# A change to a kernel

A Trainium2 kernel in Tile. Each change is traced through the code before it is run; then its result is given, and at the end why.

## The inputs

From the reference program:

~~~python
D_MODEL = 1024
BATCH = 1
SEQ = 512
DEPTH = 1
EPS = 1e-6
NEG_INF = -1e30
FORCE_SCORE = 1e4
N_BRANCH = 3
GMLP_WIDTH = 1024
GMLP_GROUPS = 4
GMLP_GROUP_DIM = GMLP_WIDTH // GMLP_GROUPS
GMLP_CHUNK = 128
NSA_HEADS = 16
NSA_KV_GROUPS = 4
NSA_HEAD_DIM = 64
NSA_HPG = NSA_HEADS // NSA_KV_GROUPS
NSA_Q_WIDTH = NSA_HEADS * NSA_HEAD_DIM
NSA_KV_WIDTH = NSA_KV_GROUPS * NSA_HEAD_DIM
CMP_BLOCK = 32
CMP_STRIDE = 16
CMP_HIDDEN = 256
SEL_BLOCK = 64
SEL_TOP_N = 16
WINDOW = 512
NSA_Q_CHUNK = 64
RNN_WIDTH = 1024
RNN_HEADS = 16
RNN_HEAD_DIM = RNN_WIDTH // RNN_HEADS
CONV_WIDTH = 4
LRU_C = 8.0
D_FF = -(-8 * D_MODEL // (3 * 256)) * 256
IN_SPLITS = (GMLP_WIDTH, GMLP_WIDTH, NSA_Q_WIDTH, 6 * NSA_KV_WIDTH, N_BRANCH * NSA_HEADS, RNN_WIDTH, RNN_WIDTH, N_BRANCH * D_MODEL)
D_IN = sum(IN_SPLITS)
kernel_name = "hybrid_gmlp_nsa_rglru_block"
~~~

The reference program's inputs, by name, type and shape:

~~~text
x: float32 [1, 512, 1024]
g_pre_mix: float32 [1, 1024]
g_post_mix: float32 [1, 1024]
g_pre_ffn: float32 [1, 1024]
g_post_ffn: float32 [1, 1024]
w_in: float32 [1, 1024, 9776]
gmlp_ln_g: float32 [1, 1024]
gmlp_ln_b: float32 [1, 1024]
gmlp_ws: float32 [1, 4, 128, 128]
gmlp_bs: float32 [1, 4, 128]
nsa_pe_k: float32 [1, 32, 64]
nsa_pe_v: float32 [1, 32, 64]
nsa_wk1: float32 [1, 2048, 256]
nsa_wk2: float32 [1, 256, 64]
nsa_wv1: float32 [1, 2048, 256]
nsa_wv2: float32 [1, 256, 64]
rnn_conv_w: float32 [1, 4, 1024]
rnn_conv_b: float32 [1, 1024]
rnn_wa: float32 [1, 16, 64, 64]
rnn_ba: float32 [1, 1024]
rnn_wx: float32 [1, 16, 64, 64]
rnn_bx: float32 [1, 1024]
rnn_lam: float32 [1, 1024]
w_br_a: float32 [1, 1024, 1024]
w_br_b: float32 [1, 1024, 1024]
w_br_c: float32 [1, 1024, 1024]
w_o: float32 [1, 1024, 1024]
w_ffn_in: float32 [1, 1024, 5632]
w_ffn_out: float32 [1, 2816, 1024]
~~~

## The kernel

This version passes the check below. Parts that the changes do not touch are left out, as marked.

~~~python
from contextlib import ExitStack
import concourse.bass as bass
import concourse.tile as tile
from concourse import mybir
from concourse._compat import with_exitstack
import concourse._compat as _compat
def _quiet(msg, *args, **kwargs):
    pass
_compat.warn_once_per_call_stack = _quiet
_compat.log.warn_once_per_call_stack = _quiet
try:
    import concourse.bass as _b
    _b.log.warn_once_per_call_stack = _quiet
except Exception:
    pass
F32 = mybir.dt.float32
F32R = mybir.dt.float32r
I32 = mybir.dt.int32
AF = mybir.ActivationFunctionType
OP = mybir.AluOpType
PSUM = bass.MemoryType.PSUM
S = 512
D = 1024
NK = 8
G = 4
NCMP = 31
NFF = 22
EPS = 1e-6
GELU_K = 0.044715
GELU_C = 0.7978845608028654
V_PRE, V_POST, V_PREF, V_POSTF, V_LNG, V_LNB = 0, 8, 16, 24, 32, 40
V_CW, V_CB, V_BA, V_BX, V_LAM = 48, 80, 88, 96, 104
NVEC = 112
T_XR, T_U, T_CMP, T_QKV, T_MG = 0, 16, 24, 28, 40
OUT_SHAPE = (S, D)
@with_exitstack
def hybrid_block(ctx: ExitStack, tc: tile.TileContext, A, out):
    nc = tc.nc
    V, SC, GP, PE, SY = nc.vector, nc.scalar, nc.gpsimd, nc.tensor, nc.sync
    const = ctx.enter_context(tc.tile_pool(name="const", bufs=1))
    mid = ctx.enter_context(tc.tile_pool(name="mid", bufs=1))
    stage = ctx.enter_context(tc.tile_pool(name="stage", bufs=2))
    merge = ctx.enter_context(tc.tile_pool(name="merge", bufs=1))
    wts = ctx.enter_context(tc.tile_pool(name="wts", bufs=2))
    big = ctx.enter_context(tc.tile_pool(name="big", bufs=1))
    phase = [None]
    TAGS = {"h": 4, "y": 4, "m": 2}
    PHASES = ({"slab": 3, "wab": 2, "vt": 2, "xc": 1, "tg": 2}, {"q": 2, "k": 1, "v": 1, "P": 2, "yb": 2, "mask": 1, "q32": 2, "tg": 1, "pc": 1},
              {"mo": 4, "x": 2, "gb": 1, "f": 1, "fx": 1})
    BANKS = [{"mm": 6, "tr": 2}, {"mm": 2, "sc": 2, "tr": 3, "o": 1}, {"mm": 6, "tr": 2}]
    psum = [None, None, None]
    def next_banks(i):
        if psum[0]:
            psum[0].__exit__(None, None, None)
        psum[0] = tc.tile_pool(name=f"psum{i}", bufs=1, space=PSUM, reuse_waits="tile")
        psum[1:] = psum[0].__enter__(), BANKS[i]
    def next_phase(i):
        if phase[0]:
            phase[0].__exit__(None, None, None)
        phase_pool.clear()
        phase[0] = tc.tile_pool(name=f"phase{i}", bufs=1, reuse_waits="tile")
        pool = phase[0].__enter__()
        for t in PHASES[i]:
            phase_pool[t] = (pool, PHASES[i][t])
    phase_pool = {}
    cnt = [0]
    def nm(s):
        cnt[0] += 1
        return f"{s}_{cnt[0]}"
    def slab(name, dt=F32, tag="slab", shape=(4, S)):
        pool, bufs = (merge if tag == "m" else big, TAGS[tag]) if tag in TAGS else phase_pool[tag]
        return pool.tile([128, *shape], dt, tag=tag, name=nm(name), bufs=bufs)
    def row(name, dt=F32, tag="row"):
        pool, bufs = phase_pool[tag] if tag in phase_pool else (mid, 6)
        return pool.tile([128, S], dt, tag=tag, name=nm(name), bufs=bufs)
    def bank(tag):
        return psum[1].tile([128, S], F32, tag=tag, name=nm(tag), bufs=psum[2][tag])
    class Pair:
        def __init__(self, name, dt=F32, tag="slab"):
            self.t = [slab(name, dt, tag) for _ in range(2)]
        def __getitem__(self, k):
            return self.t[k // 4][:, k % 4, :]
    def f32(ap):
        return ap.bitcast(F32)
    def split(src, hi, lo, lo_eng=None):
        res["hi"] = SC.activation(hi, src, AF.Copy)
        e = lo_eng or V
        if e is GP:
            GP.tensor_sub(lo, src, f32(hi))
        else:
            res["lo"] = V.tensor_sub(lo, src, f32(hi))
    res = {}
    wlist = []
    def w_in(*tiles):
        wlist.extend((A["w_in"][t], None) for t in tiles)
    def w_branch(i, j0=0, j1=8):
        for j in range(j0, j1):
            w_in(T_MG + 8 * i + j)
            wlist.append((A["w_br"][i, j], None))
    wlist += [(A["w_v"][i], None) for i in range(8)]
    w_in(T_CMP, *range(0, 8, 2), *range(1, 8, 2), *range(8, 16, 2), *range(9, 16, 2), T_CMP + 1)
    wlist.append((A["w_gate"], "gate"))
    w_in(T_CMP + 2, T_CMP + 3)
    w_in(T_MG + 16, T_MG + 17)
    for j in range(8):
        wlist.append((A["w_br"][2, j], None))
        if j < 6:
            w_in(T_MG + 18 + j)
    w_in(*range(T_U, T_U + 8), *range(T_QKV, T_QKV + 3))
    wlist += [(A["w_vp"][0, i], None) for i in range(2)]
    FILL = (3, 2, 3, 8)
    fill = []
    for j in range(8):
        fill += [(A["w_in"][T_MG + j], None), (A["w_br"][0, j], None)]
    for g in range(G):
        wlist += fill[:FILL[g]]
        fill = fill[FILL[g]:]
        if g < G - 1:
            w_in(*range(T_QKV + 3 * g + 3, T_QKV + 3 * g + 6))
        if g == 1:
            wlist += [(A["w_vp"][1, i], None) for i in range(2)]
    w_branch(1)
    wlist += [(A["w_o"][k], t) for k, t in enumerate(["h"] * 4 + ["f"] + ["m"] * 2 + [None])]
    HEAD, LAST, LASTV = 2, 2, 2
    WAIT, STEP = (5, 6, 7), (1, 1, 2)
    wlist += [(A["w_fi"][i], None if i < 2 else "h") for i in range(2 * HEAD)]
    wstop = [len(wlist)]
    NS = 9
    NP = NFF // 2 - NS
    wlist += [(A["w_fo"][i], "y" if i < 2 else None) for i in range(NP)]
    wfirst_half = len(wlist)
    wlist += [(A["w_fo"][NFF // 2 + i], "y" if NP - LAST <= i < NP - 2 else None) for i in range(NP)]
    wready = {}
    wnext = [0]
    wfirst = []
    def wload(upto):
        while wnext[0] < min(upto, wstop[0]):
            i = wnext[0]
            ap, tag = wlist[i]
            raw = stage.tile([128, 1024], F32, tag="raw", name=nm("raw"), bufs=2)
            parts = [slice(0, 512), slice(512, 1024)] if i == 0 else [slice(0, 1024)]
            for n, p in enumerate(parts):
                res["ld"] = (SC if i == n == 0 else SY).dma_start(raw[:, p], ap[:, p])
                if i == 0:
                    x_in(n + 1)
            if tag == "gate":
                hi = lo = wts.tile([128, 1024], F32R, tag="hi", name=nm("hi"), bufs=3)
                SC.activation(hi, raw, AF.Copy)
                r, h = (t.rearrange("p (k m) -> p k m", m=128)[:, :, 64:] for t in (raw, hi))
                V.tensor_sub(h, r, f32(h))
                wready[i] = (hi, lo)
                wnext[0] += 1
                continue
            if tag:
                u = slab("u", F32R, tag, (2, 1024))
                hi, lo = u[:, 0], u[:, 1]
            else:
                hi = wts.tile([128, 1024], F32R, tag="hi", name=nm("hi"), bufs=3)
                lo = wts.tile([128, 1024], F32R, tag="lo", name=nm("lo"), bufs=3)
            todo = [(raw[:, p], hi[:, p], lo[:, p], V) for p in parts]
            if i == 0:
                wfirst.extend(todo)
            else:
                split(*todo[0])
            wready[i] = (hi, lo)
            wnext[0] += 1
    wcur = [0]
    def unit():
        i = wcur[0]
        wcur[0] += 1
        wload(i + 3)
        return wready.pop(i)
    def passes(ps, hi, lo, xh, xl, m=128, n0=0, n1=S):
        t = 0
        for k in range(NK):
            for w, x in ((hi, xh), (hi, xl), (lo, xh)):
                res["mm"] = PE.matmul(ps[:m, n0:n1], w[:, k * 128:k * 128 + m], x[k][:, n0:n1], start=(t == 0),
                          stop=(t == 3 * NK - 1))
                t += 1
                if t % 6 == 0 and t < 3 * NK:
                    yield
    def half_passes(ps, hi, lo, i):
        t = 0
        n = slice(256 * i, 256 * i + 256)
        for k in range(NK):
            x = res["A"][i, k // 4]
            for w, l in ((hi, 0), (hi, 1), (lo, 0)):
                res["mm"] = PE.matmul(ps[:, n], w[:, k * 128:k * 128 + 128], x[:, l, k % 4, :], start=(t == 0),
                                      stop=(t == 3 * NK - 1))
                t += 1
                if t % 6 == 0 and t < 3 * NK:
                    yield
    def matrix(ps, xh, xl, m=128):
        hi, lo = unit()
        yield from passes(ps, hi, lo, xh, xl, m)
    next_phase(0)
    next_banks(0)
    def const0(shape, name):
        return phase_pool["slab"][0].tile(shape, F32, name=name, bufs=1)
    xt = Pair("xt", tag="m")
    def x_in(k):
        SY.dma_start(xt[k], A["xT"][:, k, :])
    x_in(0)
    vec = const0([128, NVEC], "vec")
    SY.dma_start(vec, A["vec"])
    wload(1)
    ones = const0([128, 128], "ones")
    V.memset(ones, 1.0)
    warm = const.tile([128, 1], F32, name="warm")
    V.memset(warm, 0.0)
    SC.activation(warm, warm, AF.Exp)
    ident = const.tile([128, 128], F32, name="ident")
    GP.memset(ident, 0.0)
    GP.affine_select(ident, ident, pattern=[[-1, 128]], compare_op=OP.not_equal, fill=1.0,
                     base=0, channel_multiplier=1)
    cmask = const.tile([128, 4, 32], F32, name="cmask")
    GP.memset(cmask, 0.0)
    GP.affine_select(cmask, cmask, pattern=[[128, 4], [-16, 32]], compare_op=OP.is_ge,
                     fill=-1e30, base=-31, channel_multiplier=1)
    V.memset(cmask[:, :, 31:32], -1e30)
    seen = const.tile([128, 1], F32, name="seen")
    GP.memset(seen, 1.0)
    GP.affine_select(seen, seen, pattern=[[0, 1]], compare_op=OP.is_ge, fill=0.0, base=-31,
                     channel_multiplier=1)
    eps = const.tile([128, 1], F32, name="eps")
    V.memset(eps, EPS)
    def rsqrt(dst, src, n, scale, eps):
        a = const.tile([128, 8], F32, tag="rs_a", name=nm("rs_a"), bufs=2)[:, :n]
        ib = const.tile([128, 8], I32, tag="rs_i", name=nm("rs_i"), bufs=2)[:, :n]
        t = const.tile([128, 8], F32, tag="rs_t", name=nm("rs_t"), bufs=2)[:, :n]
        V.tensor_scalar(a, src, scale, eps, op0=OP.mult, op1=OP.add)
        V.tensor_scalar(ib, a.bitcast(I32), 1, None, op0=OP.logical_shift_right)
        V.tensor_scalar(dst.bitcast(I32), ib, -1.0, float(0x5F3759DF), op0=OP.mult, op1=OP.add)
        for _ in range(3):
            V.tensor_mul(t, dst, dst)
            V.scalar_tensor_tensor(t, t, -0.5, a, op0=OP.mult, op1=OP.mult)
            V.scalar_tensor_tensor(dst, t, 1.5, dst, op0=OP.add, op1=OP.mult)
    def spread(ps, col):
        for c in range(4):
            PE.matmul(ps[:, c * 128:(c + 1) * 128], col[:, c:c + 1].to_broadcast([128, 128]), ident,
                      start=True, stop=True)
    pw = bank("mm")
    for _ in range(11):
# ... lines 244 to 246 left out
    def scaled(k):
        g = vec[:, V_PRE + k:V_PRE + k + 1]
        SC.activation(gh[k], xt[k], AF.Copy, scale=g)
        V.scalar_tensor_tensor(gl[k], xt[k], g, f32(gh[k]), op0=OP.mult, op1=OP.subtract)
# ... lines 251 to 266 left out
    ssx = const.tile([128, 4], F32, name="ssx")
    rstd = const.tile([128, 4], F32, name="rstd")
    rmul = const.tile([128, 3, 4], F32, name="rmul")
# ... lines 270 to 329 left out
    def gelu2(x, dst, c=None):
        s = row("gs")
        SC.activation(s, x, AF.Square, scale=GELU_K ** 0.5 if c is None else rmul[:, 0, c:c + 1])
        V.scalar_tensor_tensor(s, s, 1.0, x, op0=OP.add, op1=OP.mult)
        SC.activation(s, s, AF.Tanh, scale=GELU_C if c is None else rmul[:, 1, c:c + 1])
        V.scalar_tensor_tensor(dst, s, 1.0, x, op0=OP.add, op1=OP.mult)
    wab = {}
    def load_wab():
        raw = slab("wabr", shape=(NK, 2, 128))
# ... lines 339 to 353 left out
    def xr_tile(b, c):
# ... lines 355 to 360 left out
        def cw(w):
            return vec[:, V_CW + 8 * w + k:V_CW + 8 * w + k + 1]
# ... lines 363 to 366 left out
        X = [row("x0", F32R), row("x1", F32R)]
# ... lines 368 to 407 left out
    def rec_scan(b):
        r = rec[b]
        for c in range(4):
            k = 4 * b + c
            a, t, ti = (r[n][:, c, :] for n in ("R", "T", "TI"))
            V.scalar_tensor_tensor(t, a, 1.0, t, op0=OP.add, op1=OP.mult)
            V.tensor_mul(t, t, ti)
            yield
            V.tensor_tensor_scan(ti, a, t, 0.0, op0=OP.mult, op1=OP.add)
            yield
    def rg_tile(b, c):
        ps = bank("mm")
        yield from matrix(ps, hh, hl)
        gelu2(ps, rec[b]["GG"][:, c, :])
        rec[b]["gelu"] = c + 1
    def rec_out(b):
        yc["h", b], yc["l", b] = slab("ych", F32R, "y"), slab("ycl", F32R, "y")
        for c in range(4):
            while rec[b].get("gelu", 0) <= c:
                yield
            y = row("yc32")
            V.tensor_mul(y, rec[b]["TI"][:, c, :], rec[b]["GG"][:, c, :])
            split(y, yc["h", b][:, c, :], yc["l", b][:, c, :])
            yield
# ... lines 432 to 446 left out
    def v_half(f):
# ... lines 448 to 450 left out
        def product(c, i, kk, t, hi, lo):
            k = 2 * i + kk
            x, w = ((gh, hi), (gl, hi), (gh, lo))[t]
            res["mm"] = PE.matmul(b[c], x[k][:, c * 128:(c + 1) * 128], w[:, kk * 512:kk * 512 + 512],
                                  start=(k == 0 and t == 0), stop=(k == NK - 1 and t == 2))
        for i in range(4 - LASTV):
            hi, lo = unit()
            if f == 0:
# ... lines 459 to 464 left out
            for c in range(4):
# ... lines 466 to 468 left out
                yield
        us = [unit() for _ in range(LASTV)]
        for c in range(4):
            for i in range(LASTV):
                for kk in range(2):
                    for t in range(3):
                        product(c, 4 - LASTV + i, kk, t, *us[i])
                yield
            gelu2(b[c], gm["v"][c // 2][:, c % 2, f * 512:f * 512 + 512], c)
    def v_norm():
        st = const0([128, 4, 2, 6], "bnst")
        ag = const.tile([128, 4, 2], F32, name="bnag")
        sd = const.tile([128, 2, 4], F32, name="bnsd")
# ... lines 482 to 491 left out
        for c in range(4):
            v = gm["v"][c // 2][:, c % 2, :]
            V.tensor_scalar(v, v, sd[:, 0, c:c + 1], sd[:, 1, c:c + 1], op0=OP.mult, op1=OP.add)
            yield
    sums = tc.dram_tile([NS, 2, 128, 2, 512], F32, name="sums")
    def sums_prep(first):
        r = {}
        for _ in range(first):
            yield
        for s in range(NS + 1):
            if s:
                x = r[s - 1]
                with tc.issue_after(res["lo"].ins):
                    V.tensor_sub(x[:, 1, 0], x[:, 1, 1], x[:, 1, 0])
                V.tensor_add(x[:, 0, 0], x[:, 0, 0], x[:, 1, 0])
                V.tensor_tensor(x[:, :, 1], x[:, :, 1], x[:, 0:1, 0].to_broadcast([128, 2, 512]), op=OP.subtract)
                for i in range(2):
                    SY.dma_start(sums[s - 1, i], x[:, :, i])
            if s < NS:
                x = r[s] = slab("fo", shape=(2, 2, 512))
                for n in range(2):
                    with tc.issue_after(res["ld"].ins):
                        SY.dma_start(x[:, n].rearrange("p a n -> p (a n)"), A["w_fo"][n * (NFF // 2) + NFF // 2 - NS + s])
            yield
            yield
    ya = {}
    def u_tile(j):
# ... lines 519 to 530 left out
        cb = mid.tile([128, 1, 128], F32, tag="cb", name=nm("cb"), bufs=2)
# ... lines 532 to 541 left out
    gates = const.tile([128, 4, 64], F32, name="gates")
    kcb = const.tile([128, G, 64], F32, name="kcb")
    vch = const.tile([128, S], F32R, name="vch")
    vcl = const.tile([128, S], F32R, name="vcl")
# ... lines 546 to 566 left out
    def cmp_tile(i):
# ... lines 568 to 571 left out
        X = comp[kv][:, :, :, 1:33]
# ... lines 573 to 585 left out
    def compress(kv):
# ... lines 587 to 593 left out
        X = comp[kv]
# ... lines 595 to 611 left out
        pb = mid.tile([128, 2, 1], F32, tag="pb", name=nm("pb"), bufs=2)
# ... lines 613 to 651 left out
    at = {}
# ... lines 653 to 656 left out
    def behind(gen):
        for i, _ in enumerate(gen):
            if i == 2 and pending:
                pending.pop(0)()
            yield
    def q_tile(g, p):
        if p == 0:
            at[g] = dict(q=slab("q", F32R, "q"), q32=[None, None])
        Q = at[g]["q"]
# ... lines 666 to 676 left out
    def k_tile(g):
        K = slab("K", F32R, "k", (2, 2, S))
        at[g]["k"] = K
        ps = bank("mm")
        yield from behind(matrix(ps, hh, hl))
        for br in range(2):
            own, other = slice(64 * br, 64 * br + 64), slice(64 - 64 * br, 128 - 64 * br)
            SC.activation(K[own, 0, br, :], ps[own], AF.Copy)
            V.tensor_sub(K[own, 1, br, :], ps[own], f32(K[own, 0, br, :]))
            SY.dma_start(f32(K[other, :, br, :]), f32(K[own, :, br, :]))
        yield
    def v_pair(n):
        us = [unit() for _ in range(2)]
        bs = [bank("mm") for _ in range(2)]
        for c in range(4):
# ... lines 692 to 700 left out
            if c == 1:
                while n == 1 and 1 not in done:
                    yield
                VV = slab("V", F32R, "v", (4, 2, 2, 2, 64))
# ... lines 705 to 711 left out
    def cmp_probs(g):
# ... lines 713 to 720 left out
        P = at[g]["pc"] = row("pc", tag="pc").rearrange("p (a h n) -> p a h n", a=4, h=4)
        P3 = P.rearrange("p a h n -> p (a h) n")
        st = mid.tile([128, 2, 4, 4], F32, tag="pcst", name=nm("pcst"), bufs=2)
# ... lines 724 to 737 left out
    def late(g):
        return 3 if g < G - 1 else 2
    def cmp_values(g):
        P = at[g]["pc"]
# ... lines 742 to 744 left out
        PT = [row("pct", F32R) for _ in range(2)]
# ... lines 746 to 760 left out
    class Unit:
        po = {}
        def __init__(self, g, a, brs):
            self.g, self.a, self.brs, self.n = g, a, brs, 128 * (a + 1)
            self.blocks = [(br, kt) for br in brs for kt in range(a + 1)]
            self.last = (1, a)
            self.pt = {}
        def part(self, j, br):
            o = self.brs.index(br) * self.n
            return self.T[:, j, o:o + self.n]
        def scores(self, j):
            g, a, n, brs = self.g, self.a, self.n, self.brs
            w = len(brs)
            if j == 0:
                self.T = slab("P", tag="P")
                self.st = mid.tile([128, 3, 4, w], F32, tag="ast", name=nm("ast"), bufs=3)
# ... lines 777 to 788 left out
            if j == 3:
# ... lines 790 to 796 left out
                for b, br in enumerate(brs):
                    o = b * n
                    t = self.T[:, own:4, o:o + n]
                    V.tensor_tensor(t, t, st[:, 2, own:4, b:b + 1].to_broadcast([128, 4 - own, n]), op=OP.mult)
        def turn(self, br, kt):
            pt = bank("tr")
            for j in range(4):
                PE.transpose(pt[:, j * 128:(j + 1) * 128], self.part(j, br)[:, kt * 128:(kt + 1) * 128], ident)
            ph, pl = row("ph", F32R), row("pl", F32R)
            split(pt, ph, pl)
            self.pt[br, kt] = ph, pl
# ... lines 808 to 830 left out
    def mask_in():
        mask[0] = slab("mask", tag="mask", shape=(S,))
        GP.memset(mask[0], 0.0)
        GP.affine_select(mask[0][:, 384:], mask[0][:, 384:], pattern=[[-1, 128]], compare_op=OP.is_ge,
                         fill=-1e30, base=0, channel_multiplier=1)
    def attention(fills):
        slot = [0]
        LAG_T, LAG_V, LAG_C, LAG_K = 3, 3, 2, 3
        def steps(g, slots):
            units = [Unit(g, 0, (0, 1)), Unit(g, 1, (0, 1))] + [Unit(g, a, (br,)) for a in range(2, 4) for br in range(2)]
            SQ = [(n, j) for n in range(len(units)) for j in range(4)]
            TQ = [(n, b) for n, u in enumerate(units) for b in u.blocks]
            VQ = list(TQ)
# ... lines 844 to 847 left out
            while SQ or TQ or VQ:
# ... lines 849 to 852 left out
                while room > 0:
# ... lines 854 to 857 left out
                    elif TQ and sdone.get(TQ[0][0], 1e9) + LAG_T <= t and len(TQ) + 3 > len(VQ):
                        n, b = TQ.pop(0)
                        units[n].turn(*b)
                        tslot[n, b] = t
                        if b == units[n].blocks[-1]:
# ... lines 863 to 878 left out
        def cmp_step():
            wait[0] += 1
            if wait[0] % LAG_C == 0:
                next(compressed, None)
        def chain():
            for g in range(G):
                if g:
                    yield from cmp_probs(g)
                while g not in ready:
                    yield
                yield from cmp_values(g)
                cmp_done.add(g)
# ... lines 891 to 910 left out
    def yb_split():
        yb["h"], yb["l"] = Pair("ybh", F32R, "y"), Pair("ybl", F32R, "y")
        for k in range(NK):
            split(yb["y"][k], yb["h"][k], yb["l"][k])
        yield
    mg = {}
    def gate_part(b, j):
        ps = bank("mm")
        yield from matrix(ps, hh, hl)
        if b == "b":
            if j == 0:
                mg["t"] = slab("tg", tag="fx")
            t = mg["t"][:, j % 4, :]
        else:
            t = row("tg", tag="tg")
        mg[b, j] = t
        res["tanh"] = SC.activation(t, ps, AF.Tanh, scale=0.5)
    def branch_part(b, j, y):
        ps = bank("mm")
        yield from matrix(ps, y["h"], y["l"])
        if "m" not in mg:
            mg["m"] = Pair("merged", tag="m")
        t = mg.pop((b, j))
        m = mg["m"][j]
        if b == "c":
            V.scalar_tensor_tensor(m, t, 1.0, ps, op0=OP.add, op1=OP.mult)
        else:
            V.scalar_tensor_tensor(t, t, 1.0, ps, op0=OP.add, op1=OP.mult)
            V.tensor_add(m, m, t)
            if b == "b":
                if j == 0:
                    mg["h"], mg["l"] = Pair("mh", F32R, "mo"), Pair("ml", F32R, "mo")
                split(m, mg["h"][j], mg["l"][j])
    def rows_in():
        gb = slab("gb", tag="gb", shape=(2, D))
        res["gb"] = gb
        SC.dma_start(gb[:, 0], bass.AP(tensor=A["grow"].tensor, offset=A["grow"].offset, ap=[[0, 128], [1, D]]))
        SC.dma_start(gb[:, 1], bass.AP(tensor=A["grow"].tensor, offset=A["grow"].offset + D,
                                       ap=[[0, 128], [1, D]]))
        V.tensor_scalar(gb[:, 0], gb[:, 0], -0.25, None, op0=OP.mult)
        V.tensor_scalar(gb[:, 1], gb[:, 1], -0.5, None, op0=OP.mult)
        xs = [slab("xr", tag="x", shape=(2, D)) for _ in range(2)]
        for i in range(2):
            SC.dma_start(xs[i], A["x"][:, 2 * i:2 * i + 2, :])
        res["x"] = [xs[c // 2][:, c % 2, :] for c in range(4)]
        res["ss"] = const.tile([128, 4, 4], F32, name="ss")
        res["A"] = {(i, f): slab("A", F32R, "y", (2, 4, 256)) for i in range(2) for f in range(2)}
    WO = ((0, 1), (2,), (3,))
# ... lines 959 to 976 left out
    def root2(dst, src, n):
        t = const.tile([128, 3, 2], F32, tag="r2", name=nm("r2"), bufs=2)
        a, root, u = (t[:, i, :n] for i in range(3))
        SC.activation(root, src, AF.Sqrt, scale=1.0 / D, bias=eps)
        V.tensor_scalar(a, src, 1.0 / D, EPS, op0=OP.mult, op1=OP.add)
        V.reciprocal(dst, root)
        V.tensor_mul(u, dst, dst)
        V.tensor_mul(u, u, a)
        V.scalar_tensor_tensor(dst, u, -3.0, dst, op0=OP.add, op1=OP.mult)
    def wo_norm(n):
        b, ss, gb = res["wo", n], res["ss"], res["gb"]
        cs = WO[n]
        c0, m = cs[0], len(cs)
        q = slice(c0, c0 + m)
        y = {}
        for c in cs:
            for f in range(2):
                j = row("junk")
                SC.activation(j, b[c, f], AF.Square, scale=0.5, accum_out=ss[:, f, c:c + 1])
                y[c, f] = row("yg")
                V.tensor_mul(y[c, f], b[c, f], gb[:, 0, f * 512:f * 512 + 512])
        yield 1
        V.tensor_add(ss[:, 0, q], ss[:, 0, q], ss[:, 1, q])
# ... lines 1000 to 1016 left out
        F = res["F"]
        for c in cs:
            for f in range(2):
                x = row("xn")
                fs = slice(f * 512, f * 512 + 512)
                V.scalar_tensor_tensor(x, res["x"][c][:, fs], ss[:, 3, c:c + 1], gb[:, 1, fs],
                                       op0=OP.mult, op1=OP.mult)
                pt = bank("tr")
# ... lines 1025 to 1038 left out
    def token_sums():
        F = res["F"]
        spill()
        prep.load(HEAD)
        prep.load(HEAD + 1)
        V.tensor_sub(F[2], F[0], F[2])
        yield 1
# ... lines 1046 to 1049 left out
        for n, f in (("S3", 2), ("S2", 0), ("S1", 3), ("S4", 1)):
            res[n] = slab(n, F32R, "mo", (2, 4, 256))
            split(F[f], res[n][:, 0], res[n][:, 1])
            yield 1
        for step in prep.steps(HEAD):
            step()
            yield 1
    def spill():
        d = tc.dram_tile([4, 128, D], F32, name="x1")
        res["x1"] = d
        for c in range(4):
            SY.dma_start(d[c], res["x"][c])
    def unspill(c):
        if c == 0:
            xs = [slab("xr", tag="x", shape=(2, D)) for _ in range(2)]
            res["x"] = [xs[c // 2][:, c % 2, :] for c in range(4)]
        SY.dma_start(res["x"][c], res["x1"][c])
    ff = {"t": [], "all": []}
    def ffn_tile(j):
        if j % 4 == 0:
            ff["s"] = slab("f", tag=("m", "fx", "f", "x", "x", "y")[j // 4])
            ff["all"].append(ff["s"])
        ff["t"].append(ff["s"][:, j % 4, :])
        return ff["t"][j]
# ... lines 1074 to 1087 left out
    class Prep:
        def __init__(self):
            self.raw, self.g = {}, {}
            self.own = None
        def tiles(self):
            w = [[wts.tile([128, 1024], F32R, tag=t, name=nm(t), bufs=3) for t in ("hi", "lo")] for _ in range(3)]
# ... lines 1094 to 1105 left out
        def load(self, j):
            if j >= NFF:
                return
            if (j - HEAD) % 2:
                r = slab("raw2", tag="gb", shape=(2, 1024))
                r = [r[:, 0], r[:, 1]]
            else:
                r = [stage.tile([128, 1024], F32, tag="raw", name=nm("raw"), bufs=2) for _ in range(2)]
            for i in range(2):
                SY.dma_start(r[i], A["w_fi"][2 * j + i])
            self.raw[j] = r
        def steps(self, j):
            if j >= NFF:
                return []
            if self.own is None:
                self.tiles()
            g = self.own[(j - HEAD) % 2]
            r, T = self.raw[j], self.T
            B = {"B11": r[0][:, :512], "B21": r[0][:, 512:], "B12": r[1][:, :512], "B22": r[1][:, 512:]}
            def b_pair():
                split(r[0], *g["B11", "B21"])
            def t13():
                V.tensor_sub(T[:, 0], B["B11"], B["B12"])
                V.tensor_sub(T[:, 1], B["B22"], B["B12"])
            def t24():
                V.tensor_add(T[:, 2], B["B22"], T[:, 0])
                V.tensor_sub(T[:, 3], B["B21"], T[:, 2])
            def s13():
                split(T[:, 0:2, :].rearrange("p a n -> p (a n)"), *g["T1", "T3"])
            def s22():
                split(B["B22"], *g["B22"])
            def s24():
                split(T[:, 2:4, :].rearrange("p a n -> p (a n)"), *g["T2", "T4"])
# ... lines 1139 to 1141 left out
    PRODUCTS = {"P1": ("B11", (0, 0)), "P2": ("B21", (0, 1)), "P3": ("B22", "S4"), "P4": ("T4", (1, 1)),
# ... lines 1143 to 1150 left out
            first = p in ("P1", "P7", "P2")
            if first:
                d[p] = bank("mm")[:, :256]
            ps = d[{"P6": "P1", "P5": "P1", "P3": "P1", "P4": "P7"}.get(p, p)]
            for k in range(4):
                ks = slice(k * 128, k * 128 + 128)
                for t, (w, l) in enumerate(((hi, 0), (hi, 1), (lo, 0))):
                    res["mm"] = PE.matmul(ps, w[:, ks], x[:, l, k, :], start=(first and k == t == 0),
                                          stop=(k == 3 and t == 2), skip_group_check=not first)
        def rows(j):
            d = st[j]
            x, y = row("fx"), row("fy")
            d.update(a=x[:, :256], b=x[:, 256:], d=y[:, :256], f=ffn_tile(j))
        def keep(j, n):
            SC.activation(st[j][n], st[j]["P1"], AF.Copy)
        def step(j, name):
            if j < j0 or j >= j1:
                return
            d = st.setdefault(j, {})
            if name[0] == "P":
                product(j, name)
            if name == "P1":
                rows(j)
                keep(j, "a")
            elif name == "P6":
                keep(j, "b")
            elif name == "P5":
                keep(j, "d")
            elif name == "C11":
                V.tensor_add(d["a"], d["a"], d["P2"])
                SC.activation(d["a"], d["a"], AF.Silu)
            elif name == "C22":
                V.tensor_add(d["d"], d["d"], d["P7"])
            elif name == "C12":
                V.tensor_mul(d["f"][:, :256], d["a"], d["P1"])
            elif name == "C21":
                V.tensor_add(d["b"], d["b"], d["P7"])
                res["silu"] = SC.activation(d["b"], d["b"], AF.Silu)
                V.tensor_mul(d["f"][:, 256:], d["b"], d["d"])
        for j in range(j0, j1 + 1):
            if j < j1 - 1:
                todo = prep.steps(j + 1)
                prep.load(j + 2)
            elif j == j1 - 1:
                wstop[0] = wfirst_half
                todo = [lambda: None, lambda: wload(wnext[0] + 1), lambda: down_in(0), lambda: wload(wnext[0] + 1),
                        lambda: down_in(1)]
            else:
                todo = []
            def go():
                if todo:
                    todo.pop(0)()
            if j == j1:
                for name in ("P5", "C22", "P4", "C21"):
                    if name == "P4":
                        next(tail)
                    step(j - 1, name)
                next(tail)
                step(j - 1, "P3")
                step(j - 1, "C12")
                return
            step(j, "P2")
            step(j - 1, "P5")
            step(j, "P1")
            go()
            step(j - 1, "C22")
            step(j, "C11")
            go()
            step(j, "P7")
            go()
            step(j - 1, "P3")
            step(j - 1, "C12")
            go()
            step(j, "P6")
            go()
            step(j - 1, "P4")
            step(j - 1, "C21")
            go()
    def fpair(i):
        return ff["all"][i // 2][:, i % 2 * 2:i % 2 * 2 + 2, :].rearrange("p a n -> p (a n)")
    def down_in(i):
        if i >= NP:
            return
        u = slab("fs", F32R, ("m", "gb", "h", "h", "h")[i], (2, 2, S))
        split(fpair(i), *(u[:, l].rearrange("p a n -> p (a n)") for l in range(2)))
        for n, l in enumerate("hl"):
            ff.setdefault(l, []).extend(u[:, n, k, :] for k in range(2))
    def block(ps, c, i, hi, lo, start):
        q = slice(c * 128, (c + 1) * 128)
        for kk in range(2):
            k = 2 * i + kk
            ws = slice(kk * 512, kk * 512 + 512)
            for t, (x, w) in enumerate(((ff["h"], hi), (ff["h"], lo), (ff["l"], hi))):
                PE.matmul(ps, x[k][:, q], w[:, ws], start=(start and kk == t == 0),
                          stop=(kk == 1 and t == 2), skip_group_check=True)
    def down_first():
        b = res["b0"] = [bank("mm") for _ in range(4)]
        res["gf"] = [row("gf") for _ in range(2)]
        for i in range(2):
            SC.dma_start(res["gf"][i], bass.AP(tensor=A["grow"].tensor, offset=A["grow"].offset + 2 * D + 512 * i,
                                               ap=[[0, 128], [1, 512]]))
            V.tensor_scalar(res["gf"][i], res["gf"][i], -0.5, None, op0=OP.mult)
        res["y"] = Pair("yo", tag="y")
        for i in range(NP):
            hi, lo = unit()
            down_in(i + 2)
            for c in (range(4) if i < NP - 1 else (2, 3, 0, 1)):
                block(b[c], c, i, hi, lo, i == 0)
                yield
    class Seven:
        def __init__(self):
            self.keep = [slab("kS", tag="h", shape=(8, 256)) for _ in range(2)]
            self.w, self.x = {}, {}
            self.turn = 0
        def raw(self):
            tag = (None, "m", "y", "y")[self.turn % 4]
            self.turn += 1
            if tag:
                r = slab("raw3", tag=tag, shape=(2, 1024))
                return r[:, 0], r[:, 1]
            return [stage.tile([128, 1024], F32, tag="raw", name=nm("raw"), bufs=2) for _ in range(2)]
        def stream(self):
            return [wts.tile([128, 1024], F32R, tag=t, name=nm(t), bufs=3) for t in ("hi", "lo")]
        def prep_a(self, s):
            i = NP + s
            r0, r1 = self.raw()
            SY.dma_start(r0, A["w_fo"][i])
            SY.dma_start(r1.rearrange("p (a n) -> p a n", a=2), sums[s, 0])
            yield
            w1 = self.stream()
            split(r0, *w1)
            yield
            w2 = slab("w2", F32R, "mo", (2, 1024))
            w2 = w2[:, 0], w2[:, 1]
            split(r1, *w2)
            yield
            F, k = fpair(i), self.keep[s // 8][:, s % 8]
            V.tensor_sub(F[:, 256:512], F[:, :256], F[:, 256:512])
            V.tensor_sub(k, F[:, 768:], F[:, 256:512])
            yield
            u = slab("ua", F32R, "mo", (2, 1024))
            split(F[:, :768], u[:, 0, :768], u[:, 1, :768])
            split(k, u[:, 0, 768:], u[:, 1, 768:])
            for p, x, w, o in (("P1", 0, w1, 0), ("P7", 256, w2, 512), ("P2", 512, w1, 512), ("P6", 768, w2, 0)):
                self.x[s, p] = [u[:, l, x:x + 256] for l in range(2)]
                self.w[s, p] = [t[:, o:o + 512] for t in w]
            yield
        def prep_b(self, s):
            i = NP + s
            r0, r1 = self.raw()
            SY.dma_start(r0[:, 512:], A["w_fo"][NFF // 2 + i, :, 512:])
            SY.dma_start(r1.rearrange("p (a n) -> p a n", a=2), sums[s, 1])
            yield
            w1 = [t[:, :512] for t in self.stream()]
            split(r0[:, 512:], *w1)
            yield
            w2 = slab("w3", F32R, "mo", (2, 1024))
            w2 = w2[:, 0], w2[:, 1]
            split(r1, *w2)
            yield
            F, k = fpair(i), self.keep[s // 8][:, s % 8]
            V.tensor_add(F[:, 256:512], k, F[:, :256])
            V.tensor_sub(F[:, 512:768], F[:, 512:768], k)
            yield
            u = slab("ub", F32R, "mo", (2, 1024))
            split(F[:, 256:], u[:, 0, :768], u[:, 1, :768])
            for p, x, w, o in (("P5", 0, w2, 512), ("P3", 256, w1, 0), ("P4", 512, w2, 0)):
                self.x[s, p] = [u[:, l, x:x + 256] for l in range(2)]
                self.w[s, p] = [t[:, o:o + 512] for t in w]
            yield
        def product(self, s, p, ps, start):
            (xh, xl), (hi, lo) = self.x[s, p], self.w[s, p]
            for c in range(2):
                q = slice(c * 128, c * 128 + 128)
                for t, (x, w) in enumerate(((xh, hi), (xh, lo), (xl, hi))):
                    res["mm"] = PE.matmul(ps[c], x[:, q], w, start=(start and t == 0), stop=(t == 2),
                                          skip_group_check=True)
    def close_first(c, ps, add):
        ss = res["ss"]
        y = res["y"].t[0][:, c, :]
        V.tensor_add(y, ps, add)
        j = row("junk")
        SC.activation(j, y, AF.Square, accum_out=ss[:, 0, c:c + 1])
        V.tensor_mul(y, y, res["gf"][0])
        V.tensor_scalar(ss[:, 3, c:c + 1], ss[:, 0, c:c + 1], 1.0 / D, EPS, op0=OP.mult, op1=OP.add)
    def sweeps(sv):
        b = res["b0"]
        zu = slab("zu", tag="h")
        z, u3 = [zu[:, n, :] for n in range(2)], [zu[:, n + 2, :] for n in range(2)]
        for n in range(2):
            SC.activation(z[n], b[2 + n], AF.Copy)
        X2, X1, X3 = b[:2], [bank("mm") for _ in range(2)], [bank("tr") for _ in range(2)]
        X4 = [bank("mm") for _ in range(2)]
        steps = iter(())
        def go(n=9):
            for _ in range(n):
                next(steps, None)
        for s in range(NS):
            end = s >= NS - 2
            for p, X in (("P1", X1), ("P6", X3), ("P7", X4)) + (() if end else (("P2", X2),)):
                sv.product(s, p, X, s == 0 and p != "P2")
                go(2)
            go()
            if not end:
                steps = sv.prep_a(s + 2)
        for s in (NS - 2, NS - 1):
            sv.product(s, "P2", X2, False)
            steps = sv.prep_b(s - NS + 2)
            if s == NS - 2:
                p1, u2 = [[row("p1") for _ in range(2)] for _ in range(2)]
                for n in range(2):
                    SC.activation(p1[n], X1[n], AF.Copy)
                for n in range(2):
                    V.tensor_add(X3[n], X3[n], p1[n])
                for n in range(2):
                    SC.activation(u2[n], X3[n], AF.Copy)
                for n in range(2):
                    V.tensor_add(X4[n], X4[n], u2[n])
                for n in range(2):
                    SC.activation(u3[n], X4[n], AF.Copy)
            go()
        for n in range(2):
            close_first(n, X2[n], p1[n])
        X5 = [bank("mm") for _ in range(2)]
        for s in range(NS):
            for p, X in (("P5", X5), ("P3", X3), ("P4", X4)):
                sv.product(s, p, X, s == 0 and p == "P5")
                go(2)
                if s == NS - 1 and p == "P5":
                    p5 = [row("p5") for _ in range(2)]
                    for n in range(2):
                        SC.activation(p5[n], X5[n], AF.Copy)
                    for n in range(2):
                        V.tensor_add(X5[n], X5[n], u3[n])
                if s == NS - 1 and p == "P3":
                    for n in range(2):
                        V.tensor_add(X3[n], X3[n], p5[n])
            go()
            if s + 2 < NS:
                steps = sv.prep_b(s + 2)
            elif s + 2 == NS:
                wstop[0] = len(wlist)
        for n in range(2):
            close_first(2 + n, X4[n], z[n])
        res["b1"] = X3 + X5
    def down_last():
        b = res["b1"]
        def close(c):
            ss = res["ss"]
            y = res["y"].t[1][:, c, :]
            j = row("junk")
            SC.activation(j, b[c], AF.Square, accum_out=ss[:, 1, c:c + 1])
            V.tensor_mul(y, b[c], res["gf"][1])
            t = const.tile([128, 3], F32, tag="cl", name=nm("cl"), bufs=2)
            root, a, u = (t[:, i:i + 1] for i in range(3))
            r = ss[:, 2, c:c + 1]
            SC.activation(root, ss[:, 1, c:c + 1], AF.Sqrt, scale=1.0 / D, bias=ss[:, 3, c:c + 1])
            V.tensor_scalar(a, ss[:, 1, c:c + 1], 1.0 / D, ss[:, 3, c:c + 1], op0=OP.mult, op1=OP.add)
            V.reciprocal(r, root)
            V.scalar_tensor_tensor(u, r, a, r, op0=OP.mult, op1=OP.mult)
            V.scalar_tensor_tensor(r, u, -3.0, r, op0=OP.add, op1=OP.mult)
            cut = [(1, 0, 512), (0, 0, 512)] if c < 3 else [(1, 0, 512), (0, 0, 256), (0, 256, 512)]
            for n, (i, lo, hi) in enumerate(cut):
                y = res["y"].t[i][:, c, lo:hi]
                fs = slice(i * 512 + lo, i * 512 + hi)
                V.scalar_tensor_tensor(y, y, r, res["x"][c][:, fs], op0=OP.mult, op1=OP.add)
                (SC if n == 1 else SY).dma_start(out[c * 128:(c + 1) * 128, fs], y)
        for c in range(4):
            unspill(c)
        for i in range(NP - LAST):
            hi, lo = unit()
            for c in (2, 3, 0, 1):
                block(b[c], c, i, hi, lo, False)
                yield
        us = [unit() for _ in range(LAST)]
        for c in range(4):
            for i in range(LAST):
                block(b[c], c, NP - LAST + i, *us[i], False)
                yield
            close(c)
    def run(main, side=None, rate=1.0, keep=False):
        credit = 0.0
        late = []
        for m in main:
            for w in m:
                for x in late:
                    x[0] -= 1
                if late and late[0][0] <= 0:
                    if next(late[0][1], 0) == 0:
                        late.pop(0)
                if w:
                    late.append([w, m])
                    break
                credit += rate
                while side is not None and credit >= 1.0:
                    credit -= 1.0
                    if next(side, 0) == 0:
                        side = None
            credit += rate
        for _, m in late:
            for _ in m:
                pass
        if side is not None and not keep:
            for _ in side:
                pass
    def seq(*gens):
        for g in gens:
            for _ in g:
                yield 1
    def both(*gens):
        gens = list(gens)
        while gens:
            for g in list(gens):
                if next(g, 0) == 0:
                    gens.remove(g)
                else:
                    yield 1
    def rnn(b):
        return [t(b, c) for t in (xr_tile, rg_tile) for c in range(4)]
    def qkv(g):
        return [q_tile(g, 0), q_tile(g, 1), k_tile(g)] + ([v_pair(g // 2)] if g % 2 == 0 else [])
    def branch(b, y, j0=0, j1=8):
        r = []
        for j in range(j0, j1):
            r += [gate_part(b, j), branch_part(b, j, y)]
        return r
    run([v_half(0), v_half(1), cmp_tile(0)], seq(norm(), load_wab()))
    side = seq(softplus(), rec_batch(0), rec_batch(1), rec_scan(0), rec_out(0), rec_scan(1), rec_out(1))
    run(rnn(0) + rnn(1) + [cmp_tile(1), gate_tile(), cmp_tile(2), cmp_tile(3)], side, 0.3, True)
    run([compress(0), gate_part("c", 0), gate_part("c", 1)], side)
    yc["h"], yc["l"] = ([yc[n, k // 4][:, k % 4, :] for k in range(NK)] for n in "hl")
    ahead = [x for j in range(8) for x in [branch_part("c", j, yc)] + ([gate_part("c", j + 2)] if j < 6 else [])]
    prep_fo = sums_prep(1)
    def then(gen):
        yield from gen
        next(prep_fo, None)
    run([then(x) for x in ahead], seq(compress(1), gmlp_prep(), v_norm()))
    run([then(u_tile(j)) for j in range(8)])
    next_phase(1)
    next_banks(1)
    for tag in ("sc", "sc", "o"):
        bank(tag)
    mask_in()
    run(qkv(0))
    run([], seq(cmp_probs(0)))
    fill = [("a", x) for x in branch("a", ya)]
    fills = []
    for g in range(G):
        fills.append(fill[:FILL[g]])
        fill = fill[FILL[g]:]
        if g < G - 1:
            fills[g] += list(zip("qqkv", qkv(g + 1)))
    attention(fills)
    run([], yb_split())
    next_phase(2)
    next_banks(2)
    rows_in()
    run(branch("b", yb))
    with tc.issue_after(res["tanh"].ins):
        SC.activation(warm, warm, AF.Sqrt)
    run([wo_pass(0)])
    first, second = wo_norm(0), wo_norm(1)
    run([wo_pass(1)], first, 1.0, True)
    run([wo_pass(2)], both(first, second), 2.0)
    run([ffn_head(HEAD)], seq(wo_norm(2), token_sums()))
    first = down_first()
    ffn_fast(HEAD, NFF, first)
    with tc.issue_after(res["silu"].ins):
        SC.activation(warm, warm, AF.Sqrt)
    sv = Seven()
    run([first], seq(sv.prep_a(0), sv.prep_a(1)), 1.0)
    sweeps(sv)
    run([down_last()])
    phase[0].__exit__(None, None, None)
    psum[0].__exit__(None, None, None)
def _tiles(w):
    k, n = w.shape
    return w.reshape(k // 128, 128, n // 128, 128).transpose(2, 1, 0, 3)
def _cols(v):
    return v.reshape(-1, 128).T
def _layout(inp):
    import numpy as np
    f = {k: np.asarray(v) for k, v in inp.items()}
    f = {k: (v if k == "x" else v[0]) for k, v in f.items()}
    x = f["x"][0]
    a = {}
    a["x"] = x.reshape(4, 128, D).transpose(1, 0, 2)
    a["xT"] = x.T.reshape(NK, 128, S).transpose(1, 0, 2)
    a["vec"] = np.concatenate(
        [_cols(f[n]) for n in ("g_pre_mix", "g_post_mix", "g_pre_ffn", "g_post_ffn",
                               "gmlp_ln_g", "gmlp_ln_b")]
        + [_cols(f["rnn_conv_w"][w]) for w in range(4)]
        + [_cols(f[n]) for n in ("rnn_conv_b", "rnn_ba", "rnn_bx", "rnn_lam")], axis=1)
    w = f["w_in"]
    u, v, q, kv, ng, xr, rg, mgate = np.split(w, np.cumsum([1024, 1024, 1024, 1536, 48, 1024, 1024]), axis=1)
    kc, vc, ks, vs, kw, vw = np.split(kv, 6, axis=1)
    parts = []
    for c in range(8):
        parts += [xr[:, 128 * c:128 * c + 128], rg[:, 128 * c:128 * c + 128]]
    parts += [u, kc, vc]
    for g in range(G):
        s = slice(64 * g, 64 * g + 64)
        parts += [q[:, 256 * g:256 * g + 256], ks[:, s], kw[:, s]]
    parts.append(mgate)
    a["w_in"] = _tiles(np.concatenate(parts, axis=1)).reshape(-1, 128, 1024)
    vp = np.stack([vs.reshape(D, G, 64), vw.reshape(D, G, 64)], axis=2)
    a["w_vp"] = vp.reshape(2, 4, 128, 2, 256).transpose(3, 0, 2, 1, 4).reshape(2, 2, 128, 1024)
    a["w_v"] = v.reshape(4, 2, 128, 2, 512).transpose(3, 0, 2, 1, 4).reshape(8, 128, 1024)
    gate = np.zeros((D, 128), w.dtype)
    gate[:, :48] = gate[:, 64:112] = ng
    a["w_gate"] = _tiles(gate).reshape(128, 1024)
    a["w_br"] = np.stack([_tiles(f[n]) for n in ("w_br_a", "w_br_b", "w_br_c")]).reshape(3, 8, 128, 1024)
    a["w_o"] = f["w_o"].reshape(NK, 128, D)
    fi = _tiles(f["w_ffn_in"])
    a["w_fi"] = np.stack([fi[:NFF], fi[NFF:]], axis=1).reshape(2 * NFF, 128, 1024)
    a["w_fo"] = f["w_ffn_out"].reshape(11, 2, 128, 2, 512).transpose(3, 0, 2, 1, 4).reshape(22, 128, 1024)
    a["grow"] = np.stack([f[n] for n in ("g_post_mix", "g_pre_ffn", "g_post_ffn")])
    wab = np.zeros((128, 2, NK, 128), w.dtype)
    for i, n in enumerate(("rnn_wa", "rnn_wx")):
        for h in range(16):
            o = 64 * (h % 2)
            wab[o:o + 64, i, h // 2, o:o + 64] = f[n][h]
    a["wab"] = wab
    a["wsT"] = f["gmlp_ws"].transpose(2, 0, 1)
    a["bs"] = np.broadcast_to(f["gmlp_bs"][None], (128, G, 128))
    a["cw1"] = np.stack([f[n].reshape(16, 128, 256).transpose(1, 0, 2) for n in ("nsa_wk1", "nsa_wv1")])
    a["cw2"] = np.stack([f[n].reshape(2, 128, 64).transpose(1, 0, 2) for n in ("nsa_wk2", "nsa_wv2")])
    pes = []
    for n in ("nsa_pe_k", "nsa_pe_v"):
        pt = f[n].T
        pes.append(np.concatenate([pt, np.roll(pt, -1, axis=1)], axis=0))
    a["cpe"] = np.stack(pes)
    return {k: np.ascontiguousarray(v) for k, v in a.items()}
def kernel(**inputs):
    import numpy as _np
    import concourse.bacc as _bacc
    from concourse.bass_utils import run_bass_kernel_spmd as _run
    arrays = _layout(inputs)
    nc = _bacc.Bacc("TRN2", target_bir_lowering=False, num_devices=1)
    feed, aps = {}, {}
    for name, a in arrays.items():
        feed[f"in_{name}"] = a
        aps[name] = nc.dram_tensor(f"in_{name}", a.shape, mybir.dt.from_np(a.dtype), kind="ExternalInput").ap()
    out = nc.dram_tensor("out", (S, D), F32, kind="ExternalOutput").ap()
    with tile.TileContext(nc) as tc:
        hybrid_block(tc, aps, out)
    r = _run(nc, [feed], core_ids=[0])
    return r.results[0]["out"][None]
~~~

## The check

Each version is built for the chip and then run in the instruction-level simulator with its race detector on. The run must end, and the outputs must be finite and agree with the reference within bounds. A version can fail by a data race, a semaphore race, a deadlock, NaN or inf, wrong values, a read of memory that it has not written, or a refusal by the build. The simulator fills memory that was never written with NaN and refuses most reads of bytes that still belong to an earlier tile. Tile gives a tile its slot at its first write; tiles of one tag take their slots in the order in which the code first writes them, while other ready work may be reordered; a deadlock over slots is found when the kernel is built. The race detector takes semaphore waits and drains, with what follows from them, as order. Queue order serves between TensorE's matmuls and transposes, except in the row-tile case below; on another engine it does not order a compute instruction's write after an earlier compute instruction's read, whatever the distance. It also counts as data races, when nothing orders them, two engines on one PSUM bank and 32-partition quadrant, reads included; two matmuls from different row tiles of one tiling mode into one bank and quadrant; and two Pool instructions in which different Q7 cores both read or both write the same 16 partitions, the cores being counted from each operand's start partition. A wait on an engine's compute instruction covers its earlier compute instructions. Most reads of SBUF or PSUM bytes last written under another tensor's name are refused, padding included.

## Change 1, to the kernel above

~~~diff
--- before.py
+++ after.py
@@ -121,11 +121,11 @@
             wlist += [(A["w_vp"][1, i], None) for i in range(2)]
     w_branch(1)
     wlist += [(A["w_o"][k], t) for k, t in enumerate(["h"] * 4 + ["f"] + ["m"] * 2 + [None])]
-    HEAD, LAST, LASTV = 2, 2, 2
+    HEAD, LAST, LASTV = 2, 1, 2
     WAIT, STEP = (5, 6, 7), (1, 1, 2)
     wlist += [(A["w_fi"][i], None if i < 2 else "h") for i in range(2 * HEAD)]
     wstop = [len(wlist)]
-    NS = 9
+    NS = 10
     NP = NFF // 2 - NS
     wlist += [(A["w_fo"][i], "y" if i < 2 else None) for i in range(NP)]
     wfirst_half = len(wlist)
@@ -1263,7 +1263,7 @@
             self.w, self.x = {}, {}
             self.turn = 0
         def raw(self):
-            tag = (None, "m", "y", "y")[self.turn % 4]
+            tag = (None, "gb", "y", "y")[self.turn % 4]
             self.turn += 1
             if tag:
                 r = slab("raw3", tag=tag, shape=(2, 1024))
@@ -1480,7 +1480,7 @@
     run([compress(0), gate_part("c", 0), gate_part("c", 1)], side)
     yc["h"], yc["l"] = ([yc[n, k // 4][:, k % 4, :] for k in range(NK)] for n in "hl")
     ahead = [x for j in range(8) for x in [branch_part("c", j, yc)] + ([gate_part("c", j + 2)] if j < 6 else [])]
-    prep_fo = sums_prep(1)
+    prep_fo = sums_prep(0)
     def then(gen):
         yield from gen
         next(prep_fo, None)
~~~

### Trace

1. Hunks in order.
- `LAST` 2→1, `NS` 9→10, so `NP = 11 - NS` goes 2→1: touches `wlist`, `sums` shape, `down_in`, `down_first`, `down_last`, `sweeps`, `keep`.
- `Seven.raw`: turns 1, 5, 9… take tag "gb" (phase 2 pool, 1 slot) instead of "m" (2 slots).
- `sums_prep(1)`→`sums_prep(0)`: the DRAM sums start one `next` earlier.

2. Weight list. First half: `w_fo[0]`, tag "y". Second half: `w_fo[11]`, condition `NP - LAST <= i < NP - 2` is `0 <= 0 < -1`, false, tag None. At `j == j1 - 1`, `wstop[0] = wfirst_half`; the first `wload(wnext[0] + 1)` loads the one unit, the second is capped by `min`. `down_in(1)` returns at `i >= NP`. `down_last`: `range(0)`, then one `unit()` after `wstop[0] = len(wlist)`, set at s=8 (`s + 2 == NS`); `block(b[c], c, 0, ...)` uses `ff["h"][0..1]`, made by `down_in(0)`. Consistent.

3. Does `sums_prep` finish? `then` gives 8+6 = 14 calls in `ahead` and 8 in the `u_tile` run: 22. Before: call 1 is the lead yield, iteration s runs at call 2+2s, s=9 at call 20. Now iteration s runs at call 1+2s, s=10 at call 21 ≤ 22. All `sums[0..9]` are written. Source index `n*11 + 1 + s`: 1..10 and 12..21, matching `i = NP + s`. `res["ld"]` and `res["lo"]` exist by call 1. "slab" slot holders are left out.

4. `keep[s // 8][:, s % 8]`: s=9 gives `keep[1][:, 1]`, in range. `fpair(1)` is `ff["all"][0][:, 2:4]`; `fpair(10)` is `ff["all"][5][:, 0:2]`, tiles 20 and 21. In range.

5. New lifetime: `ff["all"][0]` has tag `("m", ...)[0]` = "m". With NP=2, pairs 0 and 1 were both consumed by `down_in`, and the slab was free before the sweeps. Now pair 1 is read by `prep_a(0)` and `prep_b(0)`, so the slab holds an "m" slot until the end of sweep one. The other "m" slot holds `fs` from `down_in(0)`, read until `down_last`. Both fit `TAGS["m"] = 2`, provided the earlier "m" tiles are done, as those of `w_o` and `merged` are after `wo_pass`. No "m" slot is left for `raw3`, hence the move.

6. Is "gb" free for `raw3`? Holders in code order: `gb` (read in `wo_norm`), `raw2` for odd `j - HEAD`, last j=21, read by `steps(21)`. `down_in(1)` took "gb" before; it now returns early. Turns 0..19: `prep_a(0..9)` are 0..9, `prep_b(0..9)` are 10..19. "gb" is used at 1, 5, 9, 13, 17, four turns apart; each tile is read only by its own two `split` calls. Shape (2,1024) fp32 equals that of `gb`. In `prep_b` `r0[:, :512]` is neither written nor read. Closed.

7. "y" count (4 slots) during the sweeps. Before the change: `f` slab 5 (live to the last `prep_b`), `yo` Pair first written in `close_first`, two `w_fo` units freed after `down_first`, `res["A"]` four tiles. Those four are live during `ffn_fast`: products read `(0,0)`, `(0,1)`, `(1,1)`. The `f` slab at j=20 and the units take "y" slots as the A tiles die; the head of `product` is left out. The change asks for one "y" unit instead of two, which lowers demand. Turns 2 and 3 mod 4 keep "y": one `f` slab, `yo.t[0]`, two raws is 4; `yo.t[1]` is first written in `down_last`.

8. `down_first` with NP=1: four yields, order (2,3,0,1), each `start` true on its own bank. `next(tail)` is called twice in `ffn_fast`, the rest in `run([first], ...)`. `run` drains `side` after main ends, so `prep_a(0)` and `prep_a(1)` complete before `sweeps`.

9. "hi"/"lo" slots (3 each). `prep.own` holds three pairs through `ffn_fast`; the single unit is "y", so no demand there. `prep_a(0)`, `prep_a(1)` take two; `prep_a(s+2)` starts after products of s. The last unit, tag None, loads in `down_last` after `prep_b(8)`, `prep_b(9)`. Previously two were needed.

10. "mm" banks: b0 4, X1 2, then X4 2 reuse `b[2]`, `b[3]` after the `z` copies: 6. X5 follows release of X1 and X2. Independent of NS. Start flags depend on `s == 0` and on the product's name, not on `NS`.

11. Order hazard on F: `prep_a(0)` overwrites `F[:, 256:512]` of pair 1 in place; `down_in(0)` reads only columns 0:2 of the slab. Disjoint, and no `down_in(1)` reads pair 1. "h" tags: `keep` 2, `zu` 1, unchanged. The sum covers pair 0 directly plus pairs 1..10 through the sweeps: all 22 tiles.

12. Every index, slot count and generator count closes. The riskiest new access is `raw3` on one-slot "gb", closed by `if i >= NP: return` in `down_in`, which frees the slot. Residual risks lie in left-out lines ("slab" pressure at call 1) and slightly larger rounding error. The forecast is a pass.

Verdict before the run: it passes the check (chance of passing: 77 in 100).

### Result

The version passed the check.

## Why change 1 passed

A near version deadlocked:

~~~text
DeadlockException: Deadlock detected!
Tile xr_1478_10259 (needed by I-10261, InstDMACopy from kernel.py::1066) is waiting for a slot of tag 'x' of pool 'phase2' (bufs=2); all of that tag's slots are held by f_1282_8288, f_1309_8747.
Tile raw3_1360_9479 (needed by I-9480, InstDMACopy from kernel.py::1277) is waiting for a slot of tag 'm' of pool 'merge' (bufs=2); all of that tag's slots are held by f_1207_7078, fs_1343_9336.
Tile raw_1403_9782 (needed by I-9784, InstDMACopy from kernel.py::1277) is waiting for a slot of tag 'raw' of pool 'stage' (bufs=2); all of that tag's slots are held by raw_1382_9617, raw_1383_9618.
[cut]
~~~

From that version to this one:

~~~diff
--- before.py
+++ after.py
@@ -1264,5 +1264,5 @@
             self.turn = 0
         def raw(self):
-            tag = (None, "m", "y", "y")[self.turn % 4]
+            tag = (None, "gb", "y", "y")[self.turn % 4]
             self.turn += 1
             if tag:
~~~

With `NS = 10`, `NP = NFF // 2 - NS` is 1, so only pair 0 goes through `down_in`. Pair 1 moves into the sweeps, and it lies in the first `f` slab, whose tag is "m" by `("m", "fx", "f", "x", "x", "y")[j // 4]`. That slab now lives until `prep_b(0)` has read it. The second "m" slot holds `fs` from `down_in(0)`, read by `block` in `down_last`. `TAGS` gives "m" 2 slots, so none is free at turn 1, `prep_a(1)`.

The deciding rule: a tile whose tag is full waits for a holder's last access, here a read, and that access must not depend on the waiting tile. The near version asks for "m" at turn 1. Its message shows `raw3_1360_9479` waiting for tag 'm', held by `f_1207_7078` and `fs_1343_9336`, which are these two tiles: the only `f` slab with tag "m" is that of `j // 4 == 0`, and the only `fs` with tag "m" is that of `down_in(0)`. The last read of the slab in `prep_b(0)` writes `ub` of tag "mo", which is first written after `w2` of `prep_a(1)`, and `w2` is split from the waiting `raw3`. The readers of `fs` in `down_last` add onto banks that the sweeps fill, so the cycle closes. The 'x' and 'raw' waits likely stand behind it.

The line `(None, "gb", "y", "y")` avoids this. The one "gb" slot is free after the last `raw2`, because `down_in(1)` returns at `if i >= NP`. At NP = 2 the slab was fully read by `down_in(1)`, which left one "m" slot for `raw3`.

On a chip. No chip run of this version is shown, and a pass in the simulator leaves that open.

The trace in hindsight. Steps 5 and 6 decided it: both "m" slots are held, and the early return frees "gb". The near version's message confirms the two holders.

Step 5 says the slab holds its slot "until the end of sweep one". It holds it longer, until `prep_b(0)`, created after the `P2` product of s = 8 in the loop that follows that sweep.

Step 3's "slab" slot holders and step 7's release of `res["A"]` rested on left-out lines, as did step 9's "three pairs through `ffn_fast`". Step 7 calls all four `A` tiles live during `ffn_fast`, yet the printed products read only three, and `(1, 0)` has no printed reader there. The pass settles these for the build and the simulator, along with the rounding doubt of step 12.

To carry over. When a constant moves work between two paths, list again the last access of every tile under each shared tag, and check that the access that would free a slot does not depend, directly or through another tag, on a later tile asking for that tag.
